# A change to a kernel

A Trainium2 kernel in raw Bass. Each change is traced through the code before it is run; then its result is given, and at the end why.

## The inputs

From the reference program:

~~~python
D_MODEL = 1024
BATCH = 1
SEQ = 1024
DEPTH = 1
GRID_W = 64
CTX_LEN = 256
D_RNN = D_MODEL
LRU_BLOCKS = 8
LRU_BLOCK_W = D_RNN // LRU_BLOCKS
LRU_CONV_W = 4
LRU_CONV_LEFT = 2
LRU_C = 8.0
NA_HEADS = 16
HEAD_DIM = 64
D_ATT = NA_HEADS * HEAD_DIM
NA_ROWS = 8
NA_COLS = 16
ROPE_BASE = 10000.0
D_FF = ((8 * D_MODEL // 3 + 127) // 128) * 128
FFN_CONV_W = 3
FFN_CONV_LEFT = 1
N_MOD = 6
EPS = 1e-6
NEG_INF = -1e30
IN_SPLITS = (D_RNN, D_RNN + D_ATT, D_RNN + 2 * D_ATT, 2 * D_RNN + 2 * D_ATT, 2 * D_RNN + 3 * D_ATT, 2 * D_RNN + 3 * D_ATT + D_MODEL)
IN_COLS = 2 * D_RNN + 3 * D_ATT + 2 * D_MODEL
CTX_KV_COLS = D_RNN + 2 * D_ATT
kernel_name = 'hybrid_rglru_natten_dit_block'
_drawn_inputs = setup_inputs
def setup_inputs(seed: int = 0) -> dict:
    key = jax.random.key(seed)
    ks = jax.random.split(key, 32)
    L = DEPTH
    def nrm(k, shape, scale):
        return jax.random.normal(k, shape, jnp.float32) * scale
    a0 = jax.random.uniform(ks[15], (L, 2, D_RNN), jnp.float32, 0.9, 0.999)
    return {
        'x': nrm(ks[0], (BATCH, SEQ, D_MODEL), 1.0),
        'c': nrm(ks[1], (BATCH, D_MODEL), 1.0),
        'ctx': nrm(ks[2], (BATCH, CTX_LEN, D_MODEL), 1.0),
        'c_ctx': nrm(ks[3], (D_MODEL,), 1.0),
        'w_mod': nrm(ks[4], (L, D_MODEL, N_MOD * D_MODEL), 0.5 * D_MODEL ** -0.5),
        'b_mod': nrm(ks[5], (L, N_MOD * D_MODEL), 0.02),
        'norm_mix_g': 1.0 + nrm(ks[6], (L, D_MODEL), 0.02),
        'norm_ffn_g': 1.0 + nrm(ks[7], (L, D_MODEL), 0.02),
        'w_in': nrm(ks[8], (L, D_MODEL, IN_COLS), D_MODEL ** -0.5),
        'lru_conv_w': nrm(ks[9], (L, LRU_CONV_W, D_RNN), LRU_CONV_W ** -0.5),
        'lru_conv_b': nrm(ks[10], (L, D_RNN), 0.02),
        'lru_wa': nrm(ks[11], (L, 2, LRU_BLOCKS, LRU_BLOCK_W, LRU_BLOCK_W), LRU_BLOCK_W ** -0.5),
        'lru_ba': nrm(ks[12], (L, 2, D_RNN), 0.02),
        'lru_wx': nrm(ks[13], (L, 2, LRU_BLOCKS, LRU_BLOCK_W, LRU_BLOCK_W), LRU_BLOCK_W ** -0.5),
        'lru_bx': nrm(ks[14], (L, 2, D_RNN), 0.02),
        'lru_lambda': jnp.log(a0) - jnp.log1p(-a0),
        'q_norm_g': 1.0 + nrm(ks[16], (L, HEAD_DIM), 0.02),
        'k_norm_g': 1.0 + nrm(ks[17], (L, HEAD_DIM), 0.02),
        'na_rpb': nrm(ks[18], (L, NA_HEADS, 2 * NA_ROWS - 1, 2 * NA_COLS - 1), 0.1),
        'w_rnn_out': nrm(ks[19], (L, D_RNN, D_MODEL), D_RNN ** -0.5),
        'w_na_out': nrm(ks[20], (L, D_ATT, D_MODEL), D_ATT ** -0.5),
        'w_out': nrm(ks[21], (L, D_MODEL, D_MODEL), D_MODEL ** -0.5),
        'w_up': nrm(ks[22], (L, D_MODEL, 2 * D_FF), D_MODEL ** -0.5),
        'ffn_conv_w': nrm(ks[23], (L, FFN_CONV_W, 2 * D_FF), FFN_CONV_W ** -0.5),
        'ffn_conv_b': nrm(ks[24], (L, 2 * D_FF), 0.02),
        'w_down': nrm(ks[25], (L, D_FF, D_MODEL), D_FF ** -0.5),
    }
def setup_inputs(seed=0):
    import zlib
    import numpy as np
    out = dict(_drawn_inputs(seed))
    spreads = {}
    factors = {'ctx': 4.167,
     'norm_mix_g': 8.0,
     'norm_ffn_g': 8.0,
     'lru_conv_b': 5.432,
     'lru_ba': 8.0,
     'lru_bx': 8.0,
     'q_norm_g': 8.0,
     'k_norm_g': 8.0,
     'na_rpb': 39.143,
     'ffn_conv_b': 8.0}
    for name, (base, spread) in spreads.items():
        noise = np.random.default_rng([zlib.crc32(name.encode()), seed]).standard_normal(out[name].shape)
        drawn = base * np.exp(spread * noise) if base else spread * noise
        out[name] = __import__('jax').numpy.asarray(drawn.astype(out[name].dtype))
    for name, factor in factors.items():
        out[name] = (out[name] * factor).astype(out[name].dtype)
    return out
~~~

## The kernel

This version passes the check below. Parts that the changes do not touch are left out, as marked.

~~~python
from contextlib import ExitStack
import numpy as np
import concourse.bass as bass
from concourse import mybir
F32 = mybir.dt.float32
F32R = mybir.dt.float32r
ALU = mybir.AluOpType
ACT = mybir.ActivationFunctionType
AX_X = mybir.AxisListType.X
P = 128
D = 1024
KC = D // P
T = 1024
C = 256
N = C + T
# ... lines 16 to 26 left out
HALF = 512
# ... lines 28 to 32 left out
    last = None
# ... lines 34 to 36 left out
        last = pe.matmul(out, w_lo(k), x_hi(k), start=False, stop=(k == chunks - 1))
# ... lines 38 to 41 left out
        def sem(name):
            return top.enter_context(nc.semaphore(name))
        def sbuf(stack, name, shape, dt=F32):
            return stack.enter_context(nc.sbuf_tensor(name, shape, dt))
# ... lines 46 to 118 left out
SEGS = ((0, C), (C, C + HALF), (C + HALF, N))
# ... lines 120 to 124 left out
def setup_block(nc, sem, sbuf, xT, ctxT, svec, c_rows, w_modk, w_shiftT, gains, b_mod, lru_p, consts, w_fm, w_qkv,
# ... lines 126 to 128 left out
    with ExitStack() as st:
# ... lines 130 to 177 left out
        with nc.Block() as block:
            @block.sync
            def _(sp):
# ... lines 181 to 185 left out
                for k in range(KC):
                    sp.dma_start(xs[:, k, 0:C], ctxT[k]).then_inc(x_in[k], 16)
                    sp.dma_start(xs[:, k, C:N], xT[k]).then_inc(x_in[k], 16)
# ... lines 189 to 226 left out
            def _(pe):
# ... lines 228 to 255 left out
                for k in range(KC):
                    pe.wait_ge(lo_done, k + 1)
                    for unit, n in ((0, 0), (0, 1), (0, 2), (1, 1), (1, 2)):
                        c0, c1 = SEGS[n]
# ... lines 260 to 262 left out
                        pe.matmul(out, wl[:, unit, k, :], xnh[:, k, c0:c1], start=False, stop=(k == KC - 1))
            @block.scalar
            def _(act):
# ... lines 266 to 279 left out
                for s in range(2):
                    act.wait_ge(raw_in[s], 16)
                    act.copy(flat(wh, s), raw[:, s, :]).then_inc(w_hi, 1)
                act.wait_ge(wm_used, KC)
                act.copy(mrow[0:2, :, :], acc[0:2, 0:3, :]).then_inc(mod_copied, 1)
                for k in range(KC):
                    act.wait_ge(scaled, k + 1)
                    if k < SCALED_EARLY:
                        act.copy(xnh[:, k, :], xs[:, k, :]).then_inc(hi_done, 1)
                    else:
                        act.activation(xnh[:, k, 0:C], xs[:, k, 0:C], ACT.Identity, bias=mod[:, k, 1:2])
                        act.activation(xnh[:, k, C:N], xs[:, k, C:N], ACT.Identity, bias=mod[:, k, 0:1])\
                           .then_inc(hi_done, 1)
                for j in range(3):
                    act.wait_ge(raw_in[j], 16 if j == 2 else 32)
                    act.copy(q_part(qh, j), raw[:, j, :]).then_inc(w_hi, 1)
            @block.vector
            def _(dve):
# ... lines 298 to 312 left out
                def split_low(s):
                    dve.wait_ge(raw_in[s], 16)
                    dve.wait_ge(w_hi, s + 1)
                    dve.tensor_tensor(flat(wl, s), raw[:, s, :], flat(wh, s).bitcast(F32), ALU.subtract).then_inc(w_lo, 1)
# ... lines 317 to 350 left out
                split_low(0)
                normalize(1)
                split_low(1)
# ... lines 354 to 367 left out
                SIDES = ((slice(0, C), 1), (slice(C, N), 0))
                for k in range(KC + 1):
# ... lines 370 to 378 left out
                    if k >= 1:
                        j = k - 1
                        dve.wait_ge(hi_done, k)
                        if j < SCALED_EARLY:
                            dve.tensor_tensor(xnl[:, j, :], xs[:, j, :], xnh[:, j, :].bitcast(F32), ALU.subtract)\
                               .then_inc(lo_done, 1)
                        else:
                            for cols, w in SIDES:
                                last = dve.scalar_tensor_tensor(xnl[:, j, cols], xs[:, j, cols], mod[:, j, w:w + 1],
                                                                xnh[:, j, cols].bitcast(F32), ALU.add, ALU.subtract)
                            last.then_inc(lo_done, 1)
                for j in range(3):
                    dve.wait_ge(raw_in[j], 16 if j == 2 else 32)
                    dve.wait_ge(w_hi, j + 3)
                    dve.tensor_tensor(q_part(ql, j), raw[:, j, :], q_part(qh, j).bitcast(F32), ALU.subtract)\
                       .then_inc(w_lo, 1)
XR, Q0, Q1, Q2, G, MR, MN = range(7)
# ... lines 396 to 399 left out
Q_TILES = NCT + NT
ATT = 2 * NT
GROUPS_ATT = ATT // 2
# ... lines 403 to 406 left out
def mixer_programs(nc, sem, sbuf, w_fm, w_qkv, lru_w, qk_g, rpb, bias_d, consts, w_mix,
                   eps, lrup, decay, xnh, xnl, qh, ql, weights, banks, yh, yl, yr_d, yn_d, smr_d, smn_d, mix_first):
    with ExitStack() as st:
        raw, fh, fl, raw_in, w_hi, w_lo = weights
        mix_in, mix_hi, mix_lo, mix_full = mix_first
        with ExitStack() as rnn:
            sbuf(rnn, "query_weights", [P, 2 * KC * 384])
            xc = sbuf(rnn, "xc", [P, N])
            gI0 = sbuf(rnn, "gI0", [P, N])
            gR = sbuf(rnn, "gR", [P, N])
            gD = sbuf(rnn, "gD", [P, N])
            gI1 = sbuf(rnn, "gI1", [P, N])
            gA = sbuf(rnn, "gA", [P, N])
            h0 = sbuf(rnn, "h0", [P, N])
        gI = (gI0, gI1)
        att = st.enter_context(ExitStack())
# ... lines 423 to 426 left out
        with ExitStack() as rot:
# ... lines 428 to 430 left out
        kcS = sbuf(att, "kcS", [P, 2, C], F32R)
        kcX = sbuf(att, "kcX", [P, 2, C], F32R)
        vS = sbuf(att, "vS", [P, Q_TILES, 2, P], F32R)
# ... lines 434 to 439 left out
        with ExitStack() as staged:
            qkv = sbuf(staged, "qkv", [P, Q_TILES, 384])
            gel = sbuf(staged, "gel", [P, T])
            with ExitStack() as gate_weights:
                lw = sbuf(gate_weights, "lw", [P, 4, P])
            swp = sbuf(staged, "swp", [P, HALF])
        pth = sbuf(st, "probT_high", [P, RING * 7, P], F32R)
        ptl = sbuf(st, "probT_low", [P, RING * 7, P], F32R)
        stage = sbuf(st, "stage", [P, HALF])
        bias = sbuf(st, "bias", [P, 2, BIAS_ALL, GW])
        cst = sbuf(st, "cst", [P, P + 3 * GW + 2 * NT * HD])
        gqk = sbuf(st, "gqk", [P, 2, HD])
        ssq = sbuf(st, "ssq", [P, Q_TILES, 4])
        rstd = sbuf(st, "rstd", [P, 3, Q_TILES, 4])
        lp = sbuf(st, "lp", [P, 15])
        stat = sbuf(st, "stat", [P, ATT, 4])
        one = sbuf(st, "one", [P, 1])
        half_one = sbuf(st, "half_one", [P, 1])
        power = sbuf(st, "power", [P, 1])
        with ExitStack() as squares:
            sqs = sbuf(squares, "sqs", [P, 2, 256])
        yT = sbuf(st, "yT", [P, 2, 256])
        pad = sbuf(st, "pad", [P, 1288])
        ident = cst[:, 0:P]
        colmask = cst[:, P:P + GW]
# ... lines 465 to 470 stand in the diff
        q_banks = (T_ps[:, 0:HALF], T_ps[:, HALF:1024], O_ps[:, :])
        f_full = sem("b_f_full")
        f_free = sem("b_f_free")
        q_full = sem("b_q_full")
        q_free = sem("b_q_free")
# ... lines 476 to 481 stand in the diff
        gates_free = sem("b_gates_free")
        dve_step = sem("b_dve_step")
        mean_square = sem("b_mean_square")
# ... lines 485 to 489 left out
        stage_out = sem("b_stage_out")
# ... lines 491 to 513 left out
        pv_done = sem("b_pv_done")
        bottom = sem("b_bottom")
        y_done = sem("b_y_done")
        yn_out = [sem(f"b_yn_out{n}") for n in range(2)]
        SLOT = {XR: 0, G: 1, MR: 1, MN: 0}
        RAW = {Q0: 0, Q1: 1, Q2: 2, XR: 0, MR: 1, MN: 2, G: 0}
        ORDER = {Q0: 0, Q1: 1, Q2: 2, XR: 3, MR: 4, MN: 5, G: 6}
        LAST_ORDER = {Q0: 0, Q1: 1, Q2: 2, MR: 3, MN: 4}
        def split_count(u, i, last=False):
            return i * UNITS + 2 + (LAST_ORDER if last else ORDER)[u] + 1
        def raw_count(u, i):
            if RAW[u] == 0:
                return (i * 3 + 1 + {Q0: 1, XR: 2, G: 3}[u]) * 16
            if RAW[u] == 1:
                return (i * 2 + 1 + {Q1: 1, MR: 2}[u]) * 16
            return (i * 2 + {Q2: 1, MN: 2}[u]) * 16
# ... lines 530 to 538 left out
        def f_bank(j):
            return A_ps if j % 2 == 0 and j <= F_XR + 2 else F_ps
        def hi_parts(u):
            if u in (Q0, Q1, Q2):
                j = u - Q0
# ... lines 544 to 546 left out
            return (fh[:, s, :, :].rearrange("p k c -> p (k c)"), fl[:, s, :, :].rearrange("p k c -> p (k c)"))
        values = qkv[:, :, 2 * P:3 * P].rearrange("p t (h f) -> p t h f", f=HD)
        HEAD_ROWS = (slice(0, HD), slice(HD, P))
        TR_JOBS = ((kcS, kcX, 0, C, S[:, 0, 0:C]),
# ... lines 551 to 583 left out
        def sync(sp):
            following = w_fm[1:PAIRS]
            FM = {XR: (following, 0), G: (following, 1), MR: (w_fm, 2), MN: (w_fm, 3)}
            def load(u, i):
                if u in (Q0, Q1, Q2):
                    rows, n = w_qkv[1:PAIRS], u - Q0
# ... lines 590 to 596 left out
            def store_stage(dst, i, half, n):
                sp.wait_ge(sig_done, i * 4 + n + 1)
                sp.dma_start(dst[bass.ds(i, 1), :, HALF * half:HALF * half + HALF].rearrange("a p t -> (a p) t"),
                             stage[:, :]).then_inc(stage_out, 16)
            def store_y(i, tp):
                sp.wait_ge(y_done, i * GROUPS_ATT + 2 * tp + 2)
# ... lines 603 to 609 left out
            def load_y(k):
                sp.dma_start(raw[:, k % 2, :], yr_d[k]).then_inc(y_in[k % 2], 16)
            def turn(i, first, last):
# ... lines 613 to 621 stand in the diff
                sp.wait_ge(w_lo, split_count(Q1, i, last))
                load(MR, i).then_inc(raw_in[1], 16)
                sp.wait_ge(w_lo, split_count(Q2, i, last))
                load(MN, i).then_inc(raw_in[2], 16)
# ... lines 626 to 630 left out
                if not last:
                    sp.wait_ge(w_lo, split_count(XR, i))
                    load(G, i).then_inc(raw_in[0], 16)
# ... lines 634 to 636 left out
                if not last:
                    sp.wait_ge(w_lo, split_count(MR, i))
                    load(Q1, i).then_inc(raw_in[1], 16)
                    store_stage(smr_d, i, 0, 0)
                    store_stage(smr_d, i, 1, 1)
                    sp.wait_ge(w_lo, split_count(MN, i))
                    load(Q2, i).then_inc(raw_in[2], 16)
                    sp.wait_ge(w_lo, split_count(G, i))
                    load(Q0, i).then_inc(raw_in[0], 16)
# ... lines 646 to 650 left out
                else:
# ... lines 652 to 655 left out
                    sp.wait_ge(w_lo, split_count(MN, i, True))
# ... lines 657 to 674 left out
        def gpsimd(pool):
# ... lines 676 to 679 left out
            for c0, n in ((0, 2), (2 + C, 3), (261 + T, 3)):
                pool.memset(pad[:, c0:c0 + n], 0.0).then_inc(set_done, 1)
# ... lines 682 to 685 left out
            def exchange_low(i, job, sigmoids):
                src, dst, c0, n, _ = TR_JOBS[job]
                cols = slice(c0, c0 + n)
# ... lines 689 to 713 left out
                pool.tensor_tensor(rstd[:, 1, s0:s1, :], v, power[:, :].unsqueeze(1).broadcast_to(v.shape), ALU.pow)\
                    .then_inc(rms_root, 1)
            def turn(i, first, last):
# ... lines 717 to 723 stand in the diff
                pool.tensor_tensor(bias[:, :, ROW_TILE + 1:ROW_TILE + 8, :], bias[:, :, 3:10, :],
                                   colmask.unsqueeze(1).unsqueeze(1).broadcast_to([P, 2, 7, GW]), ALU.add)\
                    .then_inc(bias_done, 1)
# ... lines 727 to 754 left out
        def tensor(pe):
            def chunk(bank, u, k, c0, c1):
                out = bank[:, 0:c1 - c0]
                s = SLOT[u]
                pe.matmul(out, fh[:, s, k, :], xnh[:, k, c0:c1], start=(k == 0), stop=False)
                pe.matmul(out, fh[:, s, k, :], xnl[:, k, c0:c1], start=False, stop=False)
                return pe.matmul(out, fl[:, s, k, :], xnh[:, k, c0:c1], start=False, stop=(k == KC - 1))
            def fm(i, j, u, seg, back, bank=None):
                if back:
                    pe.wait_ge(f_free, f_count(i, j) - back)
                for k in range(KC):
                    last = chunk(f_bank(j) if bank is None else bank, u, k, *SEGS[seg])
                last.then_inc(f_full, 1)
            def q_tile(i, s, first):
                c0 = P * s
                if s == 2 and not first:
                    pe.wait_ge(y_done, i * GROUPS_ATT)
                w0 = P if s < NCT else 0
                if s >= 3:
                    pe.wait_ge(q_free, i * Q_TILES + s - 2)
                last = three_passes(pe, q_banks[s % 3][:, w0:384], lambda k: xnh[:, k, c0:c0 + P],
                                    lambda k: xnl[:, k, c0:c0 + P], lambda k: qh[:, k, w0:384],
# ... lines 777 to 791 stand in the diff
                for n in jobs:
                    dst, _, c0, cols, bank = TR_JOBS[n]
                    if dst is qpS:
# ... lines 795 to 801 left out
                    for b in range(cols // P):
                        s = (0 if dst is kcS else NCT + NT // 2 * c) + b
                        src = (qkv[:, s, 0:P] if dst is qpS else qkv[:, s, P:2 * P] if dst is kcS
# ... lines 805 to 807 left out
            def scores(i, u):
# ... lines 809 to 827 left out
                for part, k in enumerate((kcS, kcX)):
                    last = pe.matmul(b[:, P:P + C], qpS[:, h, P * t:P * t + P], k[:, h, :],
# ... lines 830 to 848 left out
            def weighted_values(i, g):
# ... lines 850 to 855 left out
                else:
                    pe.wait_ge(y_done, i * GROUPS_ATT + g)
# ... lines 858 to 869 left out
                for n, (s, n0, n1) in enumerate(blocks):
                    for part, pt in enumerate((pth, ptl)):
# ... lines 872 to 877 left out
                        last = pe.matmul(dst, vS[:, s, h, :], moving, start=(n == 0 and part == 0),
                                         stop=(n == len(blocks) - 1 and part == 1))
                last.then_inc(pv_done, 1)
            def mix_piece(k):
# ... lines 882 to 885 left out
                pe.matmul(F_ps, fh[:, 0, k, :], yh[:, k, 0:HALF], start=(k == 0), stop=False)
                pe.matmul(F_ps, fh[:, 0, k, :], yl[:, k, 0:HALF], start=False, stop=False)
                done = pe.matmul(F_ps, fl[:, 0, k, :], yh[:, k, 0:HALF], start=False, stop=(k == KC - 1))
                if k == KC - 1:
                    done.then_inc(mix_full, 1)
            def turn(i, first, last):
                if not first:
                    pe.wait_ge(bound_done, i * ATT)
                    pe.wait_ge(w_lo, i * UNITS + 2)
                    fm(i, F_G, G, 1, 5)
                    weighted_values(i - 1, GROUPS_ATT - 1)
                    if not last:
                        fm(i, F_G + 1, G, 2, 2)
                pe.wait_ge(w_lo, split_count(Q2, i, last))
                gates = GATES_FIRST if first else GATES_LAST if last else GATES_AFTER
                for s in range(Q_TILES):
                    if last and s == 6:
                        fm(i, gelu_use(i, 1), G, 2, 2)
# ... lines 904 to 908 left out
                if not last:
                    pe.wait_ge(w_lo, split_count(XR, i))
                    fm(i, F_XR, XR, 0, 2)
                else:
                    pe.wait_ge(w_lo, split_count(MR, i, True))
                    fm(i, LAST_MR, MR, 1, 2)
                transposes(i, JOBS_A)
                if not last:
                    fm(i, F_XR + 1, XR, 1, 2)
                    fm(i, F_XR + 2, XR, 2, 2)
                else:
                    fm(i, LAST_MR + 1, MR, 2, 2)
                scores(i, 0)
                if not last:
                    pe.wait_ge(w_lo, split_count(MR, i))
                    fm(i, F_MR, MR, 1, 2)
# ... lines 925 to 927 left out
                    fm(i, F_MR + 1, MR, 2, 1)
                else:
                    pe.wait_ge(f_free, f_count(i, LAST_MR))
                    scores(i, 1)
                    pe.wait_ge(w_lo, split_count(MN, i, True))
                    fm(i, LAST_MN, MN, 1, 1, F_ps)
                    transposes(i, JOBS_B)
                    fm(i, LAST_MN + 1, MN, 2, 1, F_ps)
                fill = [0]
                def piece():
                    j, k = divmod(fill[0], KC)
                    fill[0] += 1
                    if fill[0] == 1:
                        pe.wait_ge(w_lo, split_count(MN, i))
                    if k == 0:
                        pe.wait_ge(f_free, f_count(i, F_MN + j) - 1)
                    done = chunk(F_ps, MN, k, *SEGS[1 + j])
                    if k == KC - 1:
                        done.then_inc(f_full, 1)
# ... lines 947 to 963 left out
            weighted_values(PAIRS - 1, GROUPS_ATT - 1)
            mix_piece(KC - 1)
        def scalar(act):
            def split_hi(u, count):
                act.wait_ge(raw_in[RAW[u]], count)
                act.copy(hi_parts(u)[0], raw[:, RAW[u], :]).then_inc(w_hi, 1)
            def f_evac(i, j, out, func, bank=None, **kw):
                if j >= F_GATES or not (isinstance(i, int) and i == 0):
                    act.wait_ge(f_full, full_count(i, j))
                src = f_bank(j) if bank is None else bank
                return act.activation(out, src[:, 0:out.shape[1]], func, **kw).then_inc(f_free, 1)
            def q_evac(i, s, first=False):
                w0 = P if s < NCT else 0
                act.wait_ge(q_full, i * Q_TILES + s + 1)
                act.copy(qkv[:, s, w0:384], q_banks[s % 3][:, w0:384])
# ... lines 979 to 982 left out
                act.activation(sqs[:, s % 2, w0:256], q_banks[s % 3][:, w0:256], ACT.Square).then_inc(q_free, 1)
            def gate_pieces(i, d, pieces):
                for n in pieces:
# ... lines 986 to 991 stand in the diff
                act.wait_ge(f_free, f_count(i, gate_use(i, d, 5)))
                act.activation(gA[:, :], gR[:, :], ACT.Exp, scale=lp[:, 11 + d:12 + d])\
# ... lines 994 to 1000 left out
            def tr_high(i, jobs):
                for n in jobs:
                    dst, other, c0, cols, bank = TR_JOBS[n]
                    act.wait_ge(tr_full, i * JOBS + n + 1)
                    for h, rows in enumerate(HEAD_ROWS):
                        last = act.copy(dst[rows, h, c0:c0 + cols], bank[rows, 0:cols])
                    last.then_inc(tr_hi, 1)
                    if other is not None:
                        act.wait_ge(tr_hi, i * JOBS + n + 1)
                        for h, rows in enumerate(HEAD_ROWS):
                            last = act.copy(other[HEAD_ROWS[1 - h], h, c0:c0 + cols],
                                            dst[rows, h, c0:c0 + cols].bitcast(F32))
# ... lines 1013 to 1015 left out
            def v_high(i):
                act.wait_ge(yr_ready, i + 1)
                act.copy(vS[:, :, :, 0:HD], values).then_inc(v_hi, 1)
# ... lines 1019 to 1023 left out
            def probT_high(i, u):
                if u == 0:
                    act.wait_ge(v_lo, i + 1)
                if u >= RING:
                    act.wait_ge(pv_done, i * GROUPS_ATT + (u - RING) // 2 + 1)
                for bank in range(2):
                    act.wait_ge(pt_full, i * (2 * ATT) + 2 * u + bank + 1)
                    act.copy(probT_blocks(pth, u, bank), probT_bank(u, bank)).then_inc(pt_hi, 1)
            def bottoms(i, g):
                rows, others = HEAD_ROWS[g % 2], HEAD_ROWS[1 - g % 2]
                act.wait_ge(pv_done, i * GROUPS_ATT + g + 1)
                act.wait_ge(y_done, i * GROUPS_ATT + (g - 1 if g else 0))
                act.copy(bot[rows, :], O_ps[others, 0:256]).then_inc(bottom, 1)
            def y_high(k):
                act.wait_ge(y_in[k % 2], (k // 2 + 1) * 16)
                act.copy(yh[:, k, :], raw[:, k % 2, :]).then_inc(y_hi, 1)
            def mix_high(n):
                act.wait_ge(mix_in, 16 * n + 16)
                act.wait_ge(f_full, full_count(PAIRS - 1, LAST_MN + 1))
                act.copy(fh[:, n, :, :].rearrange("p k c -> p (k c)"), raw[:, 2, :]).then_inc(mix_hi, 1)
            def branch(i, j, n, first, bank=None):
                if not (first and n == 0):
                    act.wait_ge(stage_out, i * 64 + n * 16)
# ... lines 1047 to 1051 left out
            for seg in range(3):
                c0, c1 = SEGS[seg]
                o = 2 if seg == 0 else 5
                act.activation(pad[:, o + c0:o + c1], S[:, seg // 2, HALF * (seg % 2):HALF * (seg % 2) + c1 - c0],
                               ACT.Copy).then_inc(f_free, 1)
            def gelu(i, half):
                f_evac(i, gelu_use(i, half), gel[:, HALF * half:HALF * half + HALF], ACT.Gelu_apprx_tanh)
            def turn(i, first, last):
                if not first:
# ... lines 1061 to 1071 stand in the diff
                    for s in range(2, 5):
                        q_evac(i, s, first)
                        gate_pieces(i, *GATES_FIRST[s])
# ... lines 1075 to 1090 left out
                else:
# ... lines 1092 to 1095 left out
                    q_evac(i, 3)
                    q_evac(i, 4)
                    root(i, 0)
                    gate_pieces(i, *GATES_AFTER[4])
                    q_evac(i, 5)
                    gate_pieces(i, *GATES_AFTER[5])
                if not last:
                    split_hi(XR, raw_count(XR, i))
                split_hi(MR, raw_count(MR, i))
                q_evac(i, 6)
                gate_pieces(i, *(GATES_FIRST if first else GATES_AFTER)[6])
                if first:
                    q_evac(i, 7)
                    gate_pieces(i, *GATES_FIRST[7])
                    decays(i, 1)
                else:
                    decays(i, 1)
                    q_evac(i, 7)
                q_evac(i, 8)
                root(i, 1)
                q_evac(i, 9)
                def conv_in(seg):
                    c0, c1 = SEGS[seg]
                    o = 2 if seg == 0 else 5
                    f_evac(i, F_XR + seg, pad[:, o + c0:o + c1], ACT.Copy)
                if not last:
                    conv_in(0)
                else:
                    load_tanh(i)
                    split_hi(MN, raw_count(MN, i))
# ... lines 1126 to 1141 left out
                else:
                    split_hi(MN, raw_count(MN, i))
                    branch(i, F_MR + 1, 1, first)
                for u in range(ATT):
# ... lines 1146 to 1150 left out
                    if not last:
                        if u == 3:
                            split_hi(G, raw_count(G, i))
# ... lines 1154 to 1165 left out
            bottoms(PAIRS - 1, GROUPS_ATT - 1)
        def vector(dve):
            def split_low(u, i, last=False):
                dve.wait_ge(raw_in[RAW[u]], raw_count(u, i))
                dve.wait_ge(w_hi, split_count(u, i, last))
                hi, lo = hi_parts(u)
                dve.tensor_tensor(lo, raw[:, RAW[u], :], hi.bitcast(F32), ALU.subtract).then_inc(w_lo, 1)
# ... lines 1173 to 1183 left out
            def conv(i, first):
# ... lines 1185 to 1193 left out
                for o, p0, n in ((0, 0, C), (C, 259, T)):
                    then(dve.tensor_scalar(xc[:, o:o + n], pad[:, p0:p0 + n], lp[:, 0:1],
                                           lp[:, 4:5], ALU.mult, ALU.add))
                    for k in range(1, 4):
                        last = dve.scalar_tensor_tensor(xc[:, o:o + n], pad[:, p0 + k:p0 + k + n],
                                                        lp[:, k:k + 1], xc[:, o:o + n],
# ... lines 1200 to 1206 stand in the diff
                dve.tensor_reduce(ssq[:, s, g0:4], sqs[:, s % 2, HD * g0:256].rearrange("p (g f) -> p g f", f=HD),
                                  AX_X, ALU.add).then_inc(sq_used, 1)
            def gated_input(i, d):
                dve.wait_ge(f_free, f_count(i, gate_use(i, d, 5)))
                then(dve.tensor_tensor(gI[d][:, :], gI[d][:, :], xc[:, :], ALU.mult))
# ... lines 1212 to 1215 left out
            def scan(i, d, part=0):
# ... lines 1217 to 1225 left out
                else:
                    then(dve.tensor_tensor_scan(g[:, C - 1::-1], gA[:, C - 1::-1], g[:, C - 1::-1], 0.0,
                                                ALU.mult, ALU.add))
                    then(dve.tensor_tensor_scan(g[:, N - 1:C - 1:-1], gA[:, N - 1:C - 1:-1],
                                                g[:, N - 1:C - 1:-1], g[:, 0:1], ALU.mult, ALU.add))
                    dve.wait_ge(gates_free, i + 1)
                    then(dve.tensor_tensor(h0[:, C:N], h0[:, C:N], g[:, C:N], ALU.add))
            def rnn_out(i):
                dve.wait_ge(f_free, f_count(i, gelu_use(i, 1)))
                dve.tensor_tensor(gel[:, :], gel[:, :], h0[:, C:N], ALU.mult).then_inc(yr_ready, 1)
# ... lines 1236 to 1278 left out
            def tr_low(i, jobs):
                for n in jobs:
                    dst, _, c0, cols, bank = TR_JOBS[n]
                    dve.wait_ge(tr_hi, i * JOBS + n + 1)
                    for h, rows in enumerate(HEAD_ROWS):
                        last = dve.tensor_tensor(dst[HEAD_ROWS[1 - h], h, c0:c0 + cols], bank[rows, 0:cols],
                                                 dst[rows, h, c0:c0 + cols].bitcast(F32), ALU.subtract)
                    last.then_inc(tr_lo, 1)
            def v_low(i):
                dve.wait_ge(v_hi, i + 1)
                dve.tensor_tensor(vS[:, :, :, HD:P], values, vS[:, :, :, 0:HD].bitcast(F32), ALU.subtract)\
                   .then_inc(v_lo, 1)
            def y_low(k):
                dve.wait_ge(y_in[k % 2], (k // 2 + 1) * 16)
                dve.wait_ge(y_hi, k + 1)
                dve.tensor_tensor(yl[:, k, :], raw[:, k % 2, :], yh[:, k, :].bitcast(F32), ALU.subtract)\
                   .then_inc(y_lo, 1)
            def mix_low(n):
# ... lines 1297 to 1299 left out
                dve.tensor_tensor(flat(fl), raw[:, 2, :], flat(fh).bitcast(F32), ALU.subtract).then_inc(mix_lo, 1)
# ... lines 1301 to 1315 left out
            def probT_low(i, u):
                for bank in range(2):
                    dve.wait_ge(pt_hi, i * (2 * ATT) + 2 * u + bank + 1)
                    dve.tensor_tensor(probT_blocks(ptl, u, bank), probT_bank(u, bank),
                                      probT_blocks(pth, u, bank).bitcast(F32), ALU.subtract).then_inc(pt_lo, 1)
# ... lines 1321 to 1327 left out
            def outputs(i, g, first):
                tp, rows = g // 2, HEAD_ROWS[g % 2]
                dve.wait_ge(bottom, i * GROUPS_ATT + g + 1)
# ... lines 1331 to 1335 left out
            def turn(i, first, last):
                base[0] = i * total[0]
                steps[0] = 0
# ... lines 1339 to 1354 stand in the diff
                    mean_squares(i, 0)
                else:
                    head_squares(i, 4)
                scan(i, 0)
                if not first:
                    head_squares(i, 5)
                    mean_squares(i, 0)
                if not last:
                    split_low(XR, i)
                split_low(MR, i, last)
                head_squares(i, 6)
                inverse_roots(i, 0)
                head_norm(1, *CHUNKS[0])
                if first:
                    head_squares(i, 7)
                gated_input(i, 1)
                rotate(1, 0, krot[0])
                if not first:
                    head_squares(i, 7)
                dve.wait_ge(roped, i * 4 + 1)
                head_norm(0, NCT, CHUNKS[0][1])
                complement(i, 1)
                rotate(0, 0, qrot[0])
                head_squares(i, 8)
                scan(i, 1, 0)
                head_squares(i, 9)
# ... lines 1381 to 1384 left out
                if last:
                    split_low(MN, i, True)
# ... lines 1387 to 1396 left out
                if not last:
                    split_low(MN, i)
                for u in range(ATT):
# ... lines 1400 to 1410 left out
                    elif u == 4:
                        split_low(G, i)
                if last:
                    outputs(i, GROUPS_ATT - 1, False)
# ... lines 1415 to 1421 left out
        return sync, gpsimd, tensor, scalar, vector, (yr_out, stage_out, yn_out, y_lo, bound_done)
# ... lines 1423 to 1428 left out
def merge_programs(nc, sem, sbuf, xT, w_mix, w_ff, c_rows, w_modT, bm, mod, sc, total, x1, x1_d, yh, yl, yn_d, smr_d,
                   smn_d, weights, every, mixer_over, mix_first, ffn_first):
    raw, wh, wl = weights[0:3]
    with ExitStack() as st:
# ... lines 1433 to 1440 left out
        yr_out, stage_out, yn_out, yr_lo, scores_read = mixer_over
# ... lines 1442 to 1459 left out
        def sync(sp):
# ... lines 1461 to 1466 left out
            sp.wait_ge(stage_out, PAIRS * 64)
# ... lines 1468 to 1484 left out
        def gpsimd(pool):
            pool.wait_ge(yr_out, PAIRS * 16)
            pool.wait_ge(stage_out, PAIRS * 64)
# ... lines 1488 to 1548 left out
        def scalar(act):
            def w_split(n, b):
                act.wait_ge(raw_in[b], (n // 2) * 16)
                act.copy(flat(wh, b), raw[:, b, :]).then_inc(w_hi, 1)
            def y_split(n):
                act.wait_ge(ys_in[n % 2], (n // 2) * 16 + 16)
                act.copy(ah[1][:, n, :], ys[:, n % 2, :]).then_inc(y_hi, 1)
# ... lines 1556 to 1568 left out
            for n in range(2):
                act.wait_ge(full, 2 * units + 2 * n - 2)
                act.wait_ge(ffn_in[n], 16)
                act.copy(flat(wh, n), raw[:, n, :]).then_inc(ffn_hi, 1)
        def vector(dve):
# ... lines 1574 to 1578 left out
            def y_split(n):
                dve.wait_ge(y_hi, n + 1)
                dve.wait_ge(ys_in[n % 2], (n // 2) * 16 + 16)
                dve.tensor_tensor(al[1][:, n, :], ys[:, n % 2, :],
                                  ah[1][:, n, :].bitcast(F32), ALU.subtract).then_inc(y_lo, 1)
            def ffn_split(n):
                dve.wait_ge(ffn_in[n], 16)
                dve.wait_ge(ffn_hi, n + 1)
                dve.tensor_tensor(flat(wl, n), raw[:, n, :], flat(wh, n).bitcast(F32), ALU.subtract).then_inc(ffn_lo, 1)
# ... lines 1588 to 1660 left out
def ffn_programs(nc, sem, sbuf, w_ff, w_down, ffn_p, mod, total, gain, ones, ident, x1, ops, xh, xl, outT, x1_d, h_d,
                 weights, every, merge_over, ffn_first):
    with ExitStack() as st:
# ... lines 1664 to 1901 left out
        def scalar(act):
            def w_high(n):
                act.wait_ge(raw_in[n % 4], raw_at(n))
                act.wait_ge(used, n - 1)
                act.copy(flat(wh, n % 2), raw_of(n)).then_inc(w_hi, 1)
# ... lines 1907 to 1924 left out
            def op_high(q, g):
# ... lines 1926 to 1942 left out
                act.copy(line(op_slot(q, g)[0]), op_source(q, g)).then_inc(op_hi, 1)
# ... lines 1944 to 1969 left out
            def down_high(c):
# ... lines 1971 to 1978 left out
                act.copy(line(w_hi_c), raw_of(UP_UNITS + c)).then_inc(down_hi, 1)
# ... lines 1980 to 1985 left out
                act.copy(h_slot(xh, c), sw[:, c % 2, :]).then_inc(down_hi, 1)
# ... lines 1987 to 1995 left out
            for q in range(STRIPS):
# ... lines 1997 to 2011 left out
                act.copy(tt[:, 0, :], every[:, BANK[A11], :]).then_inc(taken, 1)
# ... lines 2013 to 2026 left out
        def vector(dve):
            def w_low(n):
                dve.wait_ge(w_hi, n + 1)
                dve.wait_ge(raw_in[n % 4], raw_at(n))
                dve.tensor_tensor(flat(wl, n % 2), raw_of(n), flat(wh, n % 2).bitcast(F32), ALU.subtract).then_inc(w_lo, 1)
# ... lines 2032 to 2049 left out
            for i in range(KC + 1):
# ... lines 2051 to 2054 left out
                if i >= 1:
                    k = ORDER_NORM[i - 1]
                    dve.wait_ge(hi_done, i)
                    dve.scalar_tensor_tensor(xl[:, k, :], x1[:, k, :], mod[:, 3 * KC + k, 0:1],
                                             xh[:, k, :].bitcast(F32), ALU.add, ALU.subtract).then_inc(lo_done, 1)
# ... lines 2060 to 2069 left out
            def tr_sums(step):
# ... lines 2071 to 2074 left out
                dve.tensor_tensor(p0, p1, p0, ALU.subtract).then_inc(tr_sum, 1)
                dve.tensor_tensor(p1, q1, p1, ALU.subtract).then_inc(tr_sum, 1)
                dve.wait_ge(tr_sum, 4 * step + 1)
                dve.scalar_tensor_tensor(q1, q1, q_shift, p0, ALU.add, ALU.subtract).then_inc(tr_sum, 1)
                dve.wait_ge(tr_sum, 4 * step + 3)
                dve.scalar_tensor_tensor(q0, q0, q_shift, q1, ALU.add, ALU.subtract).then_inc(tr_sum, 1)
# ... lines 2081 to 2109 left out
            def op_low(q, g):
# ... lines 2111 to 2114 left out
                dve.tensor_tensor(line(lo), op_source(q, g), line(hi).bitcast(F32), ALU.subtract).then_inc(op_lo, 1)
# ... lines 2116 to 2288 left out
~~~

## The check

Each version is built for the chip and then run in the instruction-level simulator with its race detector on. The run must end, and the outputs must be finite and agree with the reference within bounds. A version can fail by a data race, a semaphore race, a deadlock, NaN or inf, wrong values, a read of memory that it has not written, or a refusal by the build. The simulator fills memory that was never written with NaN and refuses most reads of bytes that still belong to an earlier tile.

## Change 1, to the kernel above

~~~diff
--- before.py
+++ after.py
@@ -465,6 +465,9 @@
         edgemask = cst[:, P + GW:P + 3 * GW].rearrange("p (a c) -> p a c", c=GW)
         cosT = cst[:, P + 3 * GW:P + 3 * GW + NT * HD].rearrange("p (t f) -> p t f", f=HD)
         sinT = cst[:, P + 3 * GW + NT * HD:].rearrange("p (t f) -> p t f", f=HD)
+        gate_x = vS[:, :, :, :].rearrange("p t h f -> p (t h f)")
+        xch, xcl = gate_x[:, 0:N], gate_x[:, N:2 * N]
+        lwh, lwl = (a[:, :, :].rearrange("p h (m f) -> p (h m) f", f=P) for a in (kcS, kcX))
         S, lower, F_ps = banks
         T_ps, O_ps = lower[:, 0:1024], lower[:, 1024:1024 + HALF]
         A_ps = S[:, 1, HALF:1024]
@@ -476,6 +479,7 @@
         sq_used = sem("b_sq_used")
         conv_done = sem("b_conv_done")
         lw_in = sem("b_lw_in")
+        gate_hi, gate_lo = sem("b_gate_hi"), sem("b_gate_lo")
         decayed = sem("b_decayed")
         one_minus = sem("b_one_minus")
         rooted = sem("b_rooted")
@@ -613,9 +617,10 @@
                 if not first:
                     sp.wait_ge(bound_done, i * ATT)
                     load_bias(i)
-                    sp.wait_ge(pv_done, i * GROUPS_ATT)
                 sp.dma_start(lw[:, :, :].rearrange("p a b -> p (a b)"),
                              lru_w[bass.ds(i, 1)].rearrange("a p c -> (a p) c")).then_inc(lw_in, 16)
+                if not first:
+                    sp.wait_ge(pv_done, i * GROUPS_ATT)
                 sp.wait_ge(w_lo, split_count(Q0, i, last))
                 if not last:
                     load(XR, i).then_inc(raw_in[0], 16)
@@ -717,7 +722,7 @@
                 if first:
                     inverse_root(i, 0)
                 pool.wait_ge(bias_in, i * 32 + 32)
-                pool.wait_ge(conv_done, i + 1)
+                pool.wait_ge(conv_done, 2 * i + 2)
                 pool.tensor_tensor(bias[:, :, ROW_TILE:ROW_TILE + 9:8, :], bias[:, :, 2:11:8, :],
                                    edgemask.unsqueeze(1).broadcast_to([P, 2, 2, GW]), ALU.add)\
                     .then_inc(bias_done, 1)
@@ -777,15 +782,17 @@
                                     lambda k: ql[:, k, w0:384], KC)
                 last.then_inc(q_full, 1)
             def gate_pieces(i, d, pieces):
-                if d == 0 and pieces[0] == 0:
-                    pe.wait_ge(lw_in, i * 16 + 16)
-                    pe.wait_ge(conv_done, i + 1)
                 for n in pieces:
                     c0, c1 = SEGS[n % 3]
                     j = gate_use(i, d, n)
                     pe.wait_ge(f_free, f_count(i, j) - 2)
-                    pe.matmul(f_bank(j)[:, 0:c1 - c0], lw[:, 2 * (n // 3) + d, :], xc[:, c0:c1],
-                              start=True, stop=True).then_inc(f_full, 1)
+                    if d == 0 and n < 3:
+                        pe.wait_ge(gate_lo, 4 * i + n + 2)
+                    m = 2 * (n // 3) + d
+                    out = f_bank(j)[:, 0:c1 - c0]
+                    pe.matmul(out, lwh[:, m, :], xch[:, c0:c1], start=True, stop=False)
+                    pe.matmul(out, lwh[:, m, :], xcl[:, c0:c1], start=False, stop=False)
+                    pe.matmul(out, lwl[:, m, :], xch[:, c0:c1], start=False, stop=True).then_inc(f_full, 1)
             def transposes(i, jobs):
                 c = 0 if jobs == JOBS_A else 1
                 pe.wait_ge(roped, i * 4 + 2 * c + 1)
@@ -986,6 +993,13 @@
                     c0, c1 = SEGS[n % 3]
                     f_evac(i, gate_use(i, d, n), (gR, gI[d])[n // 3][:, c0:c1], ACT.Sigmoid,
                            bias=lp[:, 5 + 2 * (n // 3) + d:6 + 2 * (n // 3) + d])
+            def gate_weights_high(i):
+                act.wait_ge(lw_in, i * 16 + 16)
+                act.copy(lwh, lw[:, :, :]).then_inc(gate_hi, 1)
+            def gate_input_high(i, seg):
+                c0, c1 = SEGS[seg]
+                act.wait_ge(conv_done, 2 * i + (1 if seg == 0 else 2))
+                act.copy(xch[:, c0:c1], xc[:, c0:c1]).then_inc(gate_hi, 1)
             def decays(i, d):
                 if d == 1:
                     act.wait_ge(gates_free, i + 1)
@@ -1061,11 +1075,16 @@
                     act.wait_ge(qk_done, i * ATT)
                     for u in (Q0, Q1, Q2):
                         split_hi(u, raw_count(u, i))
+                gate_weights_high(i)
+                if not first:
                     bottoms(i - 1, GROUPS_ATT - 1)
                     act.wait_ge(yr_out, i * 16)
                 gelu(i, 0)
+                gate_input_high(i, 0)
                 if not last:
                     gelu(i, 1)
+                gate_input_high(i, 1)
+                gate_input_high(i, 2)
                 if first:
                     q_evac(i, 0, first)
                     q_evac(i, 1, first)
@@ -1200,7 +1219,15 @@
                                                         ALU.mult, ALU.add)
                         if k < 3:
                             then(last)
-                last.then_inc(conv_done, 1)
+                    last.then_inc(conv_done, 1)
+            def gate_weights_low(i):
+                dve.wait_ge(gate_hi, 4 * i + 1)
+                dve.tensor_tensor(lwl, lw[:, :, :], lwh.bitcast(F32), ALU.subtract).then_inc(gate_lo, 1)
+            def gate_input_low(i, seg):
+                c0, c1 = SEGS[seg]
+                dve.wait_ge(conv_done, 2 * i + 2)
+                dve.wait_ge(gate_hi, 4 * i + seg + 2)
+                dve.tensor_tensor(xcl[:, c0:c1], xc[:, c0:c1], xch[:, c0:c1].bitcast(F32), ALU.subtract).then_inc(gate_lo, 1)
             def head_squares(i, s):
                 g0 = 2 if s < NCT else 0
                 dve.wait_ge(q_free, i * Q_TILES + s + 1)
@@ -1339,16 +1366,25 @@
                 if not first:
                     for u in (Q0, Q1, Q2):
                         split_low(u, i, last)
+                gate_weights_low(i)
                 conv(i, first)
+                gate_input_low(i, 0)
+                gate_input_low(i, 1)
                 if not first:
                     outputs(i - 1, GROUPS_ATT - 1, False)
-                for s in range(4):
+                gate_input_low(i, 2)
+                early = not first and not last
+                for s in range(3):
                     head_squares(i, s)
+                if early:
+                    gated_input(i, 0)
+                head_squares(i, 3)
                 if first:
                     dve.wait_ge(const_in, 32)
                     then(dve.tensor_scalar(gqk[:, 0, :], gqk[:, 0, :], HD ** -0.5, None, ALU.mult))
                     head_squares(i, 4)
-                gated_input(i, 0)
+                if not early:
+                    gated_input(i, 0)
                 complement(i, 0)
                 if first:
                     head_squares(i, 5)
~~~

### Trace

1. Hunks in order.
 - Aliases: `gate_x` over `vS`, cut into `xch`, `xcl`; `lwh`, `lwl` over `kcS`, `kcX`.
 - New semaphores `gate_hi`, `gate_lo`.
 - sync: the `lw` load goes before the `pv_done` wait.
 - gpsimd: the `conv_done` wait becomes 2i+2.
 - tensor: gate matmul becomes three F32R passes; the waits on `lw_in` and `conv_done` go, `gate_lo` comes.
 - scalar: `gate_weights_high`, `gate_input_high` and their calls.
 - vector: `conv_done` rises twice per turn; low halves are added; `gated_input(i, 0)` moves earlier in middle turns.

2. Shapes. `vS` holds Q_TILES·2·128 = 10·256 = 2560 elements per partition, and N = 1280, so `xch` = [0:1280) and `xcl` = [1280:2560) fill it exactly. `kcS` is [P, 2, 256]; "p h (m f) -> p (h m) f" with f=128 gives [P, 4, 128], the shape of `lw`. All carry F32R. The matmul's stationary operand is 128×128, the moving one 256 or 512 columns, and the output at most 512 fp32, which is one bank. The operands are legal: ScalarE writes SBUF, and VectorE has two SBUF inputs that both start at partition 0, so the quadrant warning does not apply.

3. Arithmetic. The passes are hi·hi, hi·lo and lo·hi. `start=True` falls only on the first, `stop` on the third, and `then_inc(f_full, 1)` only on the third. The three stand back to back on PE, so no other group opens in that bank and quadrant between them. The Trainium skill's PSUM page says that a second opening matmul there would clear the first group's bits; none is issued. The index m = 2·(n//3)+d is the old one. The dropped lo·lo term is tiny.

4. Semaphore counts. `gate_hi` per turn: weights, then segments 0, 1, 2, so 4i+1 to 4i+4. `gate_input_low` for seg 0 waits 4i+2, for seg 2 4i+4: right. `gate_lo` comes in the same order on DVE; PE for n=0 waits 4i+2 (weights and seg 0), n=1 4i+3, n=2 4i+4. Pieces 3 to 5 and d=1 follow on PE. Turn 0: 2, 3, 4; turn 3: 14, 15, 16. Each semaphore has one incrementing engine.

5. `conv_done`: `last.then_inc` now stands inside the `for o, p0, n` loop, once for columns 0:C and once for C:N, so 2i+1 and 2i+2. ACT waits 2i+1 for seg 0 and 2i+2 otherwise; the pool waits 2i+2. The last k=3 operation is not passed to `then`, so it carries one increment as before. Of the changed waits none is left on the old count.

6. Same-engine visibility on DVE: `gate_input_low` reads `xc`, just written by DVE. The vector page warns that the drain does not make this safe; `dve.wait_ge(conv_done, 2 * i + 2)` closes it.

7. Can ACT write `kcS` while the previous turn's `scores` read it? In turns after the first, `act.wait_ge(qk_done, i * ATT)` precedes `gate_weights_high`. DVE's write of `lwl` follows `gate_hi` 4i+1, which inherits that order.

8. Can ACT write `xch` while `weighted_values(i - 1, GROUPS_ATT - 1)` reads `vS`? `bottoms(i - 1, GROUPS_ATT - 1)` waits `pv_done` at (i−1)·GROUPS_ATT + GROUPS_ATT = i·GROUPS_ATT, before any `gate_input_high`. `xcl` follows `gate_hi`. Ordered.

9. The other end: `kcS` is rewritten by `tr_high` after `tr_full`, from PE transposes. These stand after the q-tile loop that takes `gates`; matmuls complete in program order, by the tensor page. `vS` is rewritten by `v_high` after `yr_ready`, which `rnn_out` raises; before it in DVE order `gated_input(i, 1)` waits for the last d=1 gate's `f_free`. Ordered.

10. `lw`'s readers are now ACT and DVE. ACT waits `lw_in`; DVE waits `gate_hi`, which follows it. `swp` takes `lw`'s bytes, but rotations stand after `gated_input(i, 1)`, hence after both reads. Closed.

11. The moved `lw` load. `staged` is released before `pth` and `ptl` are allocated, so those rings can lie over `qkv`, `gel` and `lw`. `qkv` takes 15360 bytes and `gel` 4096, so `lw` lies at 19456 to 21504 of that range. With RING = 4, `ptl` starts at 14336 and `lw` meets its slot 1, last used by unit 13 in group 6, not by group 7 (slots 2, 3). With RING = 3 it would meet slot 2, which unit 14 of the last group uses, and the load guarded only by `bound_done` would race with PV. RING's line and the loop's tail are left out. This stays open.

12. Do `kcS`, `kcX`, `vS` overlap live bytes? `rnn` closes before `att` opens, so `att` can reuse the bytes of `query_weights`, `xc`, `gR` and the rest. `v_high`'s wait on `yr_ready` hints at something of that kind for `vS`. Lines 423 to 430, which fix the offsets, are left out. If they put `vS` over `xc` or `gR`, this would be a race; printed lines do not show it. Open as well.

13. Deadlock, start of turn: ACT weights high → DVE weights low → conv → ACT seg 0 after `bottoms` and `gelu(i, 0)`. `gelu` needs PE's G matmuls, which wait on `bound_done` and an earlier `w_lo`. `gelu(i, 1)` follows `weighted_values` g=7, whose wait is `y_done` (i−1)·8+7, raised by earlier `outputs`. DVE's `outputs(i - 1, 7)` waits `bottom`, which ACT gives before seg 0. No cycle.

14. Moved `gated_input(i, 0)`: in a middle turn it stands before `head_squares(i, 3)`. ACT's `root(i, 0)` after `q_evac(i, 4)` needs the d=0 gates and decay already done, so ACT has them before `q_evac(i, 5)`, the first evacuation that would reuse slot 3%2 of `sqs`. No cycle. On PE, gate pieces wait for `gate_lo`, whose DVE chain precedes every `head_squares`.

15. `xc` rewritten by the next `conv`: it follows `gate_weights_low`, which waits on `gate_hi` 4(i+1)+1, after ACT's copies. PE no longer reads `xc`.

16. Weighing: counts, shapes, passes and waits all agree. The riskiest new access is `xch` written into `vS`, closed against PV by `bottoms`' wait on `pv_done` and against `v_high` by `yr_ready`. What remains is a possible race through hidden offsets (steps 11 and 12). The forecast is a pass, with a data race the likeliest failure.

Verdict before the run: it passes the check (chance of passing: 60 in 100).

### Result

The version failed with a data race.

~~~text
RaceCondition: Single-core race (core 0)
WRITE(gR) without proper synchronization with prior op READ(kcX) which is PE instruction #254, but this WRITE is only synchronized with PE instructions through #251.
Prior Instruction I-1957 :  PE Matmult out=[dt.float32@banks_set+3584:[[4096, 128], [1, 512]]] in=[dt.float32r@vS_set+256:[[2560, 128], [1, 512]], dt.float32r@kcX_set:[[512, 128], [1, 128]]] start_tensor_calc=False stop_tensor_calc=True tile_size=(128, 128) tile_position=(0, 0)  update:S[b_f_full]++1
Current Instruction I-14001 : ACT Activation wait:S[b_f_full]>=1 out=[dt.float32@gR_set:[[1280, 128], [1, 256]]] in=[dt.float32@banks_set+1536:[[4096, 128], [1, 256]], dt.float32@lp_set+5:[[15, 128], [1, 1]], 1, 0] func=ActivationFunctionType.Sigmoid  update:S[b_f_free]++1
~~~

## Trying a fix

Step 12 left this open. PE #254 is the third pass of piece 1: `lwl` in `kcX` times `xch` from column 256. ACT's write to `gR`, columns 0:256, evacuates piece 0; `b_f_full` 1 proves PE only through #251. So `gR` shares bytes with `kcX`: `att` reuses what `rnn` released, and the `lwh, lwl` alias puts operands read through d=1 under gate results. `vS`, allocated next, likely lies there too. A repair needs homes free until the last d=1 gate: `pad` after `conv`, `gI1` (each segment overwritten only after its last reader), `stage`, and `lw` in place. Step 11's moved load is the same slip: `lw` lies under the probability rings, and `bound_done` does not cover the last PV; the old `pv_done` order returns.

~~~diff
--- before.py
+++ after.py
@@ -416,4 +416,6 @@
             gR = sbuf(rnn, "gR", [P, N])
             gD = sbuf(rnn, "gD", [P, N])
+            with ExitStack() as low_inputs:
+                xcl = sbuf(low_inputs, "gate_x_low", [P, N], F32R)
             gI1 = sbuf(rnn, "gI1", [P, N])
             gA = sbuf(rnn, "gA", [P, N])
@@ -443,7 +445,11 @@
             with ExitStack() as gate_weights:
                 lw = sbuf(gate_weights, "lw", [P, 4, P])
+            with ExitStack() as low_weights:
+                lwl = sbuf(low_weights, "gate_w_low", [P, 4, P], F32R)
             swp = sbuf(staged, "swp", [P, HALF])
         pth = sbuf(st, "probT_high", [P, RING * 7, P], F32R)
         ptl = sbuf(st, "probT_low", [P, RING * 7, P], F32R)
+        with ExitStack() as high_weights:
+            lwh = sbuf(high_weights, "gate_w_high", [P, 4, P], F32R)
         stage = sbuf(st, "stage", [P, HALF])
         bias = sbuf(st, "bias", [P, 2, BIAS_ALL, GW])
@@ -460,4 +466,6 @@
             sqs = sbuf(squares, "sqs", [P, 2, 256])
         yT = sbuf(st, "yT", [P, 2, 256])
+        with ExitStack() as high_inputs:
+            xch = sbuf(high_inputs, "gate_x_high", [P, 1288], F32R)
         pad = sbuf(st, "pad", [P, 1288])
         ident = cst[:, 0:P]
@@ -466,7 +474,8 @@
         cosT = cst[:, P + 3 * GW:P + 3 * GW + NT * HD].rearrange("p (t f) -> p t f", f=HD)
         sinT = cst[:, P + 3 * GW + NT * HD:].rearrange("p (t f) -> p t f", f=HD)
-        gate_x = vS[:, :, :, :].rearrange("p t h f -> p (t h f)")
-        xch, xcl = gate_x[:, 0:N], gate_x[:, N:2 * N]
-        lwh, lwl = (a[:, :, :].rearrange("p h (m f) -> p (h m) f", f=P) for a in (kcS, kcX))
+        def gate_high(seg):
+            c0, c1 = SEGS[seg]
+            o = 2 if seg == 0 else 5
+            return xch[:, o + c0:o + c1]
         S, lower, F_ps = banks
         T_ps, O_ps = lower[:, 0:1024], lower[:, 1024:1024 + HALF]
@@ -618,8 +627,7 @@
                     sp.wait_ge(bound_done, i * ATT)
                     load_bias(i)
+                    sp.wait_ge(pv_done, i * GROUPS_ATT)
                 sp.dma_start(lw[:, :, :].rearrange("p a b -> p (a b)"),
                              lru_w[bass.ds(i, 1)].rearrange("a p c -> (a p) c")).then_inc(lw_in, 16)
-                if not first:
-                    sp.wait_ge(pv_done, i * GROUPS_ATT)
                 sp.wait_ge(w_lo, split_count(Q0, i, last))
                 if not last:
@@ -791,7 +799,7 @@
                     m = 2 * (n // 3) + d
                     out = f_bank(j)[:, 0:c1 - c0]
-                    pe.matmul(out, lwh[:, m, :], xch[:, c0:c1], start=True, stop=False)
+                    pe.matmul(out, lwh[:, m, :], gate_high(n % 3), start=True, stop=False)
                     pe.matmul(out, lwh[:, m, :], xcl[:, c0:c1], start=False, stop=False)
-                    pe.matmul(out, lwl[:, m, :], xch[:, c0:c1], start=False, stop=True).then_inc(f_full, 1)
+                    pe.matmul(out, lwl[:, m, :], gate_high(n % 3), start=False, stop=True).then_inc(f_full, 1)
             def transposes(i, jobs):
                 c = 0 if jobs == JOBS_A else 1
@@ -996,9 +1004,10 @@
             def gate_weights_high(i):
                 act.wait_ge(lw_in, i * 16 + 16)
-                act.copy(lwh, lw[:, :, :]).then_inc(gate_hi, 1)
+                act.wait_ge(stage_out, i * 64)
+                act.copy(lwh[:, :, :], lw[:, :, :]).then_inc(gate_hi, 1)
             def gate_input_high(i, seg):
                 c0, c1 = SEGS[seg]
                 act.wait_ge(conv_done, 2 * i + (1 if seg == 0 else 2))
-                act.copy(xch[:, c0:c1], xc[:, c0:c1]).then_inc(gate_hi, 1)
+                act.copy(gate_high(seg), xc[:, c0:c1]).then_inc(gate_hi, 1)
             def decays(i, d):
                 if d == 1:
@@ -1223,10 +1232,10 @@
             def gate_weights_low(i):
                 dve.wait_ge(gate_hi, 4 * i + 1)
-                dve.tensor_tensor(lwl, lw[:, :, :], lwh.bitcast(F32), ALU.subtract).then_inc(gate_lo, 1)
+                dve.tensor_tensor(lwl[:, :, :], lw[:, :, :], lwh[:, :, :].bitcast(F32), ALU.subtract).then_inc(gate_lo, 1)
             def gate_input_low(i, seg):
                 c0, c1 = SEGS[seg]
                 dve.wait_ge(conv_done, 2 * i + 2)
                 dve.wait_ge(gate_hi, 4 * i + seg + 2)
-                dve.tensor_tensor(xcl[:, c0:c1], xc[:, c0:c1], xch[:, c0:c1].bitcast(F32), ALU.subtract).then_inc(gate_lo, 1)
+                dve.tensor_tensor(xcl[:, c0:c1], xc[:, c0:c1], gate_high(seg).bitcast(F32), ALU.subtract).then_inc(gate_lo, 1)
             def head_squares(i, s):
                 g0 = 2 if s < NCT else 0
@@ -1369,9 +1378,8 @@
                 gate_weights_low(i)
                 conv(i, first)
-                gate_input_low(i, 0)
-                gate_input_low(i, 1)
                 if not first:
                     outputs(i - 1, GROUPS_ATT - 1, False)
-                gate_input_low(i, 2)
+                for seg in range(3):
+                    gate_input_low(i, seg)
                 early = not first and not last
                 for s in range(3):
~~~

No gate operand lies under a gate result any more, except `xcl` in `gI1`, whose segments are overwritten only after `f_full` of their last reader. `conv_done` frees `pad`, `stage_out` frees `stage`, and `outputs` now precedes the `xcl` writes. The aliases add no space. Risks: a hidden tenant of `gI1`'s bytes, a store of `stage` that sync issues too late and so deadlocks, and later turns that the first run never reached. A pass is somewhat likelier than not. Chance of passing: 66 in 100.

The patched version passed the check.

The run confirms that the new homes cure the reported race; the patched version was not run on a chip. Giving up the early `lw` load and putting `outputs` before all the `xcl` writes were not tested alone. That `lw` lies "under the probability rings", uncovered by `bound_done`, guesses at RING and the loop's tail. That `gI1` and `stage` stay free long enough rests on left-out lines too.

## Why change 1 failed

The rule comes from the message and the code: tensors of scopes that closed can share bytes with later ones, whatever their names, and an engine's write there must be ordered, through semaphores, after another engine's last read of the bytes. Before Change 1 the gate passes read `lw` and `xc`, and the keys were first written later in the turn, in `tr_high`. A chip would meet the same fault: the overview page says that engines synchronize only through semaphores, so sigmoid outputs can enter the matmul as low weights (not run).

The trace in hindsight. Step 12 reached the right place and dropped it: "If they put `vS` over `xc` or `gR`, this would be a race", then "Open as well" and a forecast of a pass. Its opening question named `kcX` too, but its condition weighed `vS` alone. Step 16 then called `xch` in `vS` the riskiest new access; the access reported was `lwl` in `kcX`.

Steps 7 to 9 followed accesses under the names of `kcS`, `vS` and their aliases only; other names on those bytes were left to step 12. The printed nesting shows the danger: `rnn` holds 24576 + 7·5120 = 60416 bytes per partition, closes, and `att` is then opened, so its tensors can meet buffers live during the gates. The exact offset is not printed, but the deliberate reuse is.

Step 11's early `lw` load was left open; no run shows it as a fault, and the patched version puts it back behind the `pv_done` wait.

To carry over. When a change gives a buffer a new use, find which scopes closed before it was allocated, and what was allocated after its own scope closed. Check every tensor among these that can lie on its bytes and is live during the new use, under its own name.
